# A change to a kernel

A Trainium2 kernel in raw Bass. Each change is traced through the code before it is run; then its result is given, and at the end why.

## The inputs

From the reference program:

~~~python
D_MODEL = 1024
BATCH = 1
SEQ = 512
DEPTH = 4
N_MIXERS = 3
HEAD_DIM = 64
N_HEADS = D_MODEL // HEAD_DIM
Q_BLOCK = 128
NSA_KV_GROUPS = 4
NSA_CMP_LEN = 32
NSA_CMP_STRIDE = 16
NSA_CMP_HIDDEN = 256
NSA_SEL_LEN = 64
NSA_TOP_N = 16
NSA_WINDOW = 512
NSA_IN_DIM = N_HEADS * HEAD_DIM + 6 * NSA_KV_GROUPS * HEAD_DIM + 3 * N_HEADS
SB_IN_DIM = 3 * N_HEADS * HEAD_DIM
SWA_KV_HEADS = 2
SWA_WINDOW = 128
SWA_IN_DIM = (N_HEADS + 2 * SWA_KV_HEADS) * HEAD_DIM
D_FF = 2816
CONV_WIDTH = 3
RMS_EPS = 1e-6
NEG_INF = -1e30
SEL_FORCE = 1e4
N_NSA_LAYERS = (DEPTH + 2) // 3
N_SB_LAYERS = (DEPTH + 1) // 3
N_SWA_LAYERS = DEPTH // 3
kernel_name = "hybrid_nsa_stickbreak_swasink_convffn"
_drawn_inputs = setup_inputs
def setup_inputs(seed: int = 0) -> dict:
    key = jax.random.key(seed)
    ks = jax.random.split(key, 20)
    f32 = jnp.float32
    hd = N_HEADS * HEAD_DIM
    def nrm(k, shape, fan_in):
        return jax.random.normal(k, shape, f32) * fan_in ** -0.5
    return {
        'x': jax.random.normal(ks[0], (BATCH, SEQ, D_MODEL), f32),
        'norm_g': 1.0 + 0.1 * jax.random.normal(ks[1], (DEPTH, 4, D_MODEL), f32),
        'nsa_w_in': nrm(ks[2], (N_NSA_LAYERS, D_MODEL, NSA_IN_DIM), D_MODEL),
        'nsa_cmp_pos': 0.1 * jax.random.normal(ks[3], (N_NSA_LAYERS, 2, NSA_CMP_LEN, HEAD_DIM), f32),
        'nsa_cmp_w1': nrm(ks[4], (N_NSA_LAYERS, 2, NSA_CMP_LEN * HEAD_DIM, NSA_CMP_HIDDEN), NSA_CMP_LEN * HEAD_DIM),
        'nsa_cmp_w2': nrm(ks[5], (N_NSA_LAYERS, 2, NSA_CMP_HIDDEN, HEAD_DIM), NSA_CMP_HIDDEN),
        'nsa_w_out': nrm(ks[6], (N_NSA_LAYERS, hd, D_MODEL), hd),
        'sb_w_in': nrm(ks[7], (N_SB_LAYERS, D_MODEL, SB_IN_DIM), D_MODEL),
        'sb_w_out': nrm(ks[8], (N_SB_LAYERS, hd, D_MODEL), hd),
        'swa_w_in': nrm(ks[9], (N_SWA_LAYERS, D_MODEL, SWA_IN_DIM), D_MODEL),
        'swa_sinks': 0.5 * jax.random.normal(ks[10], (N_SWA_LAYERS, N_HEADS), f32),
        'swa_w_out': nrm(ks[11], (N_SWA_LAYERS, hd, D_MODEL), hd),
        'ffn_w_up': nrm(ks[12], (DEPTH, D_MODEL, 2 * D_FF), D_MODEL),
        'ffn_conv_w': nrm(ks[13], (DEPTH, CONV_WIDTH, 2 * D_FF), CONV_WIDTH),
        'ffn_conv_b': 0.02 * jax.random.normal(ks[14], (DEPTH, 2 * D_FF), f32),
        'ffn_w_down': nrm(ks[15], (DEPTH, D_FF, D_MODEL), D_FF),
    }
def setup_inputs(seed=0):
    import zlib
    import numpy as np
    out = dict(_drawn_inputs(seed))
    spreads = {}
    factors = {}
    for name, (base, spread) in spreads.items():
        noise = np.random.default_rng([zlib.crc32(name.encode()), seed]).standard_normal(out[name].shape)
        drawn = base * np.exp(spread * noise) if base else spread * noise
        out[name] = jnp.asarray(drawn.astype(out[name].dtype))
    for name, factor in factors.items():
        out[name] = (out[name] * factor).astype(out[name].dtype)
    return out
~~~

## The kernel

This version passes the check below. Parts that the changes do not touch are left out, as marked.

~~~python
from contextlib import ExitStack
import numpy as np
import concourse.bass as bass
from concourse import mybir
F32 = mybir.dt.float32
F32R = mybir.dt.float32r
ALU = mybir.AluOpType
ACT = mybir.ActivationFunctionType
AX_X = mybir.AxisListType.X
P = 128
D = 1024
# ... lines 12 to 17 stand in the diff
G = 4
R = H // G
SG = 2
DFF = 2816
FC = DFF // P
CMP_LEN, CMP_STRIDE, CMP_HID = 32, 16, 256
# ... lines 24 to 29 left out
RING = 4
AHEAD = 3
UP_PANELS = FC // 2
UP_UNITS = 4 * UP_PANELS
DOWN_UNITS = FC
OUT_UNITS = 2 * DC // 2
# ... lines 36 to 42 left out
class Marks:
    def __init__(self, sem, start=0):
        self.sem, self.n, self.off, self.first = sem, start, None, start
    def then(self, ins):
        ins.then_inc(self.sem, 1)
        self.n += 1
        return self.n if self.off is None else self.off + self.n
# ... lines 50 to 59 left out
        self.kinds = kinds
        self.mix_u, self.out_u, self.up_u, self.down_u = [], [], [], []
        self.mix_p, self.out_p, self.up_p, self.down_p = [], [], [], []
# ... lines 63 to 79 left out
def hybrid_layers(nc, ins, out, kinds=KIND):
    plan = Plan(kinds)
    base0 = (nc.sbuf_base + 63) // 64 * 64
    with ExitStack() as ctx:
        def sem(name):
            return ctx.enter_context(nc.semaphore(name))
        K = 1024
        A_ = 96 * K
        T_ = 184 * K
        class Space:
            def __init__(self, start, end):
                self.at, self.end = start, end
            def __call__(self, name, shape, dt):
                size = int(np.prod(shape[1:])) * (2 if dt == mybir.dt.bfloat16 else 4)
                t = nc.alloc_sbuf_tensor_at(name, shape, dt, offset=base0 + self.at)
                self.at += (size + 31) // 32 * 32
                assert self.at <= self.end, (name, self.at, self.end)
                return t
        fixed = Space(0, A_)
        h = fixed("h", [P, DC, T], F32)
        xh = fixed("xh", [P, DC, T], F32R)
        xl = fixed("xl", [P, DC, T], F32R)
        w_raw = fixed("w_raw", [P, RING, 1024], F32)
        w_hi = fixed("w_hi", [P, RING, 1024], F32R)
        w_lo = fixed("w_lo", [P, RING, 1024], F32R)
        small = Space(T_, 208 * K - 128)
        ones = small("ones", [P, P], F32)
        norm_g = small("norm_g", [P, DEPTH * 4, DC], F32)
# ... lines 108 to 113 stand in the diff
        ffn_t = Space(t_start, t_start + 16 * K + 256)
        ident = Space(t_start + 16 * K + 256, small.end)("ident", [P, P], F32)
        xo = ffn_t("xo", [P, 4, T + 2], F32)
        cv = ffn_t("cv", [P, 4, T], F32)
        norm_t = Space(t_start, small.end)
        sq = norm_t("sq", [P, 4, T], F32)
        ss = norm_t("ss", [P, T], F32)
        rn = norm_t("rn", [P, T], F32)
        dh = norm_t("dh", [P, 2, T], F32)
        arena = Space(A_, T_)
        ah = arena("ah", [P, FC, T], F32R)
        al = arena("al", [P, FC, T], F32R)
        mix_u = Space(A_, T_)("mix_u", [P, DC, T], F32)
        ffn_u = Space(16 * K, 32 * K)("ffn_u", [P, DC, T], F32)
        psum = ctx.enter_context(nc.psum_tensor("psum", [P, 8, 512], F32))
        consts_landed = sem("consts_landed")
        conv_landed = sem("conv_landed")
        x_landed = [sem(f"x_landed{k}") for k in range(DC // 2)]
        raw_landed = [sem(f"raw_landed{k}") for k in range(RING)]
        hi_done = sem("hi_done")
        split_done = sem("split_done")
        bank_done = sem("bank_done")
        units_done = sem("units_done")
        evac_v = sem("evac_v")
        evac_s = sem("evac_s")
        ones_set = sem("ones_set")
        v_chain = sem("v_chain")
        s_chain = sem("s_chain")
        g_chain = sem("g_chain")
        sq_done = sem("sq_done")
# ... lines 144 to 151 stand in the diff
        sqh_done = sem("sqh_done")
        ssh_done = sem("ssh_done")
        rsum_done = sem("rsum_done")
        rsum_read = sem("rsum_read")
        rb_done = sem("rb_done")
        zeros_set = sem("zeros_set")
# ... lines 158 to 166 left out
        for kind in kinds:
# ... lines 168 to 170 left out
        def panel_free(pe, p, i=None, step=0):
            if p >= 2:
                pe.wait_ge(evac_v, at(i, step, v_after[p - 1]))
                if s_after[p - 1]:
                    pe.wait_ge(evac_s, s_after[p - 1])
        def bank(p, o):
            return psum[:, 4 * (p % 2) + o, :]
        def load_unit(sp, src, u, i=None):
            if u >= RING or i is not None:
                sp.wait_ge(split_done, at(i, 4, u - RING + 1))
            sp.dma_start(w_raw[:, u % RING, :], src).then_inc(raw_landed[u % RING], 16)
# ... lines 182 to 192 left out
        def split_hi(act, u, i=None):
            if u >= plan.units:
                return
            act.wait_ge(raw_landed[u % RING], at(i, 16, 16 * (u // RING + 1)))
            if u >= RING or i is not None:
                act.wait_ge(units_done, at(i, 4, u - RING + 1))
            nc.scalar.activation(w_hi[:, u % RING, :], w_raw[:, u % RING, :], ACT.Copy).then_inc(hi_done, 1)
        def split_lo(dve, u, i=None):
            if u >= plan.units:
                return
            dve.wait_ge(hi_done, at(i, 4, u + 1))
            nc.vector.tensor_tensor(w_lo[:, u % RING, :], w_raw[:, u % RING, :],
                                    w_hi[:, u % RING, :].bitcast(F32), ALU.subtract).then_inc(split_done, 1)
# ... lines 206 to 223 left out
        def unit_products(pe, p, u, xhi, xlo, first, last, i=None, between=None):
            pe.wait_ge(split_done, at(i, 4, u + 1))
            unit_matmuls(p, u, xhi, xlo, first, last, last, between)
        def unit_matmuls(p, u, xhi, xlo, first, last, by_bank, between=None):
            wh = w_hi[:, u % RING, :].rearrange("p (k o c) -> p k o c", k=2, c=P)
            wl = w_lo[:, u % RING, :].rearrange("p (k o c) -> p k o c", k=2, c=P)
            order = [(k, o) for o in range(4) for k in range(2)] if by_bank else [(k, o) for k in range(2) for o in range(4)]
            for k, o in order:
                if between and k == 0:
                    between(o)
                nc.tensor.matmul(bank(p, o), wh[:, k, o, :], xhi(k), start=(first and k == 0), stop=False)
                nc.tensor.matmul(bank(p, o), wl[:, k, o, :], xhi(k), start=False, stop=False)
                mm = nc.tensor.matmul(bank(p, o), wh[:, k, o, :], xlo(k), start=False, stop=(last and k == 1))
                if by_bank and k == 1 and o < 3:
                    mm.then_inc(bank_done, 1)
            mm.then_inc(units_done, 1)
        def first_panel(pe, p, u0, n):
            panel_free(pe, p)
            for j in range(4):
                u = u0 + j
                wh = w_hi[:, u % RING, :].rearrange("p (k o c) -> p k o c", k=2, c=P)
# ... lines 245 to 258 stand in the diff
            def sums_taken(o):
                if o == (2 if by_token else 3):
                    pe.wait_ge(rsum_read, n + 1)
            for j in range(4):
                pe.wait_ge(split_done, u0 + j + 1)
                unit_matmuls(p, u0 + j, lambda k: xh[:, 2 * j + k, :], lambda k: xl[:, 2 * j + k, :], j == 0, j == 3,
                             False) if j else first_by_bank(p, u0, sums_taken)
        def first_by_bank(p, u, before):
            wh = w_hi[:, u % RING, :].rearrange("p (k o c) -> p k o c", k=2, c=P)
            wl = w_lo[:, u % RING, :].rearrange("p (k o c) -> p k o c", k=2, c=P)
            for o in range(4):
                before(o)
                for k in range(2):
                    nc.tensor.matmul(bank(p, o), wh[:, k, o, :], xh[:, k, :], start=(k == 0), stop=False)
                    nc.tensor.matmul(bank(p, o), wl[:, k, o, :], xh[:, k, :], start=False, stop=False)
                    mm = nc.tensor.matmul(bank(p, o), wh[:, k, o, :], xl[:, k, :], start=False, stop=False)
            mm.then_inc(units_done, 1)
        def x_panel(pe, p, u0, n, i=None, step=0, turn=4, ready=None, output=False, before=None, between=None):
            panel_free(pe, p, i, step)
            for j in range(4):
# ... lines 279 to 282 left out
                pe.wait_ge(split_done, at(i, turn, pe_u + 1))
                unit_matmuls(p, pe_u, lambda k: xh[:, 2 * j + k, :], lambda k: xl[:, 2 * j + k, :], j == 0, j == 3,
                             output and j == 3, between if j == 3 else None)
        def pe_rsum(pe, n, p, by_token):
            pe.wait_ge(ssh_done, 8 * (n + 1))
            panel_free(pe, p)
            mm = nc.tensor.matmul(bank(p, 3), ones[:], ss[:], start=True, stop=True)
            if by_token:
                for t in range(TC):
                    mm = nc.tensor.matmul(bank(p, 2)[:, t:t + 1], ss[:, t * P:(t + 1) * P], ones[:, 0:1],
                                          start=(t == 0), stop=(t == TC - 1), skip_group_check=True)
            mm.then_inc(rsum_done, 1)
# ... lines 295 to 303 stand in the diff
        def pe_post(pe, s, p, o):
# ... lines 305 to 330 stand in the diff
            m = ch.then(nc.gpsimd.tensor_tensor(ss[:], sq[:, 0, :], sq[:, 1, :], ALU.add))
            pool.wait_ge(sq_done, 8 * s + 3)
            pool.wait_ge(g_chain, m)
            m = ch.then(nc.gpsimd.tensor_tensor(ss[:], ss[:], sq[:, 2, :], ALU.add))
            pool.wait_ge(sq_done, 8 * s + 4)
# ... lines 336 to 345 stand in the diff
                                               xh[:, c, :].bitcast(F32), ALU.mult, ALU.subtract).then_inc(x_ready, 1)
            if u is None:
                for c in range(DC):
                    dve.wait_ge(x_landed[c // 2], 16)
                    low(c)
# ... lines 351 to 384 stand in the diff
            for c in range(2, DC):
                pool.wait_ge(sqh_done, 8 * (s + 1) + c + 1)
                pool.wait_ge(ssh_done, 8 * (s + 1) + c)
                nc.gpsimd.tensor_tensor(ss[:], ss[:], sq[:, c % 4, :], ALU.add).then_inc(ssh_done, 1)
        def pe_ffn(pe, l, n):
            u0, p0 = plan.up_u[l], plan.up_p[l]
# ... lines 391 to 397 left out
            for half in range(2):
                d0, p = plan.down_u[l] + FC // 2 * half, plan.down_p[l] + half
                s = 2 * l + 1 if kinds[0] else l
                panel_free(pe, p)
                turns = (FC // 2 - 2) // 4
                def down_unit(k, i=None):
                    pe.wait_ge(a_ready, at(i, 8, FC * l + 2 * k + 2))
# ... lines 405 to 415 left out
        def act_ffn_panel(act, l, p, i, steps):
# ... lines 417 to 419 left out
            if 0 in steps:
                if i is None or p == 0:
                    act.wait_ge(conv_landed, 32 * (l + 1))
                for q in (0, 1, 2, 3):
# ... lines 424 to 426 left out
                    nc.scalar.activation(cv[:, o, :], xo[:, o, 2:T + 2], ACT.Identity, bias=conv_b[:, bass.ds(cc, 1)],
                                         scale=conv_w[:, 2, bass.ds(cc, 1)]).then_inc(tap_done, 1)
# ... lines 429 to 432 left out
            if 2 in steps:
                for a in range(2):
                    act.wait_ge(prod_done, n2 + (a + 1))
                    nc.scalar.activation(ah[:, bass.ds(col + a, 1), :], cv[:, 2 + a, :], ACT.Copy).then_inc(ah_done, 1)
        def dve_ffn_panel(dve, ch, l, p, i, steps):
# ... lines 438 to 441 left out
            if 0 in steps:
                dve.wait_ge(units_done, at(i, 8, plan.up_u[l] + 4 * (p + 1)))
                if l or p:
                    dve.wait_ge(conv_done, n4)
                for q in range(4):
# ... lines 447 to 449 left out
                    nc.vector.tensor_tensor(xo[:, o, 2:T + 2], bank(pp, o), rb[:], ALU.mult).then_inc(xo_done, 1)
                dve.wait_ge(xo_done, n4 + 4)
                dve.sem_inc(evac_v, 1)
            for a in range(2):
                if 1 + a in steps:
# ... lines 455 to 460 left out
                    for o, m in zip((a, 2 + a), marks):
                        cc = col + (a + FC * (o // 2))
                        dve.wait_ge(v_chain, m)
                        nc.vector.scalar_tensor_tensor(
                            cv[:, o, :], xo[:, o, 0:T], conv_w[:, 0, bass.ds(cc, 1)], cv[:, o, :], ALU.mult, ALU.add).then_inc(conv_done, 1)
# ... lines 466 to 470 left out
        def pool_ffn(pool, l):
            with pool.Fori(0, UP_PANELS) as i:
                for a in range(2):
                    pool.wait_ge(silu_done, i * 2 + (2 * UP_PANELS * l + a + 1))
                    pool.wait_ge(conv_done, i * 4 + (4 * UP_PANELS * l + 2 * a + 2))
                    nc.gpsimd.tensor_tensor(cv[:, 2 + a, :], cv[:, a, :], cv[:, 2 + a, :], ALU.mult).then_inc(prod_done, 1)
        def act_ffn(act, ch, l, n, s):
# ... lines 478 to 490 left out
            d0 = plan.down_u[l]
# ... lines 492 to 496 left out
        def split_hi8(act, u, i):
            act.wait_ge(raw_landed[u % RING], i * 32 + 16 * (u // RING + 1))
            act.wait_ge(units_done, i * 8 + (u - RING + 1))
            nc.scalar.activation(w_hi[:, u % RING, :], w_raw[:, u % RING, :], ACT.Copy).then_inc(hi_done, 1)
        def split_lo8(dve, u, i):
            dve.wait_ge(hi_done, i * 8 + (u + 1))
            nc.vector.tensor_tensor(w_lo[:, u % RING, :], w_raw[:, u % RING, :],
                                    w_hi[:, u % RING, :].bitcast(F32), ALU.subtract).then_inc(split_done, 1)
        def dve_ffn(dve, ch, l, n, s):
            u0 = plan.up_u[l]
# ... lines 507 to 512 left out
            with dve.Fori(0, (UP_PANELS - 1) // 2) as i:
                ch.enter(i, 8)
                for k in range(2):
                    for j in range(4):
                        c = u0 + 4 * (k + 1) + j + AHEAD
                        split_lo8(dve, c, i)
                        dve_ffn_panel(dve, ch, l, k, i, (j,))
            ch.leave((UP_PANELS - 1) // 2)
# ... lines 521 to 530 stand in the diff
        slopes = tail(2048, "slopes", [P, H])
        sinks = tail(2112, "sinks", [P, H])
        mins = tail(2176, "mins", [P, 32])
        rsums = tail(2304, "rsums", [P, 32])
        coef = tail(2432, "coef", [P, 2, TC])
        esink = tail(2720, "esink", [P, 2, TC])
        neg_sinks = tail(2752, "neg_sinks", [P, H])
        soft = Space(t_start, t_start + 16 * K + 256)
# ... lines 539 to 542 left out
        stats = Space(tb_at, soft.end)("stats", [P, 4, TC, H], F32)
        ns = Space(A_, T_)
# ... lines 545 to 662 left out
        def sp_mixer(sp, l, kind):
# ... lines 664 to 667 left out
            if l:
                sp.wait_ge(units_done, plan.mix_u[l])
            if kind == "nsa":
                for dst, src in ((gw, "nsa_gw"), (w2k, "nsa_w2k"), (w2v, "nsa_w2v"), (pos, "nsa_pos")):
                    sp.dma_start(dst[:], ins[src][j]).then_inc(mix_landed, 16)
                for dst, src in ((dcm, "dcm"), (seen, "seen"), (dist, "dist"), (slopes, "slopes"), (sinks, "sinks")):
                    sp.dma_start(dst[:], ins[src]).then_inc(mix_landed, 16)
# ... lines 675 to 685 left out
        def kv_panel(pe, p, us, js=range(4)):
            if 0 in js:
                panel_free(pe, p)
            for j in js:
                u = us[j]
                pe.wait_ge(split_done, u + 1)
                wh = w_hi[:, u % RING, :].rearrange("p (k c) -> p k c", k=2)
                wl = w_lo[:, u % RING, :].rearrange("p (k c) -> p k c", k=2)
                for k in range(2):
# ... lines 695 to 698 left out
                    for t in range(TC):
                        tok = slice(t * P, (t + 1) * P)
                        mm = three(bank(p, 2 + t // 2)[:, 256 * (t % 2):256 * (t % 2) + 256], xh[:, c, tok], xl[:, c, tok],
                                   wh[:, k, 256:512], wl[:, k, 256:512], c == 0 and t % 2 == 0, c == DC - 1,
                                   skip_group_check=True)
                mm.then_inc(units_done, 1)
        def act_k(act, l, b, c0, n_o, rep=1):
            for o in range(n_o):
                act.wait_ge(kt_done, kc_before[l] + c0 + o + 1)
                for a in range(2):
                    g = 2 * o + a
                    src = ktmp[64 * a:64 * a + 64, o, :].unsqueeze(1).to_broadcast([64, rep, T])
                    for e in (a, 1 - a):
                        nc.scalar.activation(kh[b][64 * e:64 * e + 64, g * rep:(g + 1) * rep, :], src, ACT.Copy).then_inc(kh_done, 1)
        def dve_k_low(dve, ch, l, b, c0, n_o, rep=1):
# ... lines 714 to 757 left out
        def heads_loop(engine, ahead, turn, late=None):
# ... lines 759 to 764 left out
        def pe_attention(pe, l, kind):
# ... lines 766 to 784 left out
            def turn(it, more):
# ... lines 786 to 793 left out
                def values(s):
# ... lines 795 to 799 left out
                    for j in range(nk):
                        mm = nc.tensor.matmul(psum[:, 6 + job % 2, i * DH:(i + 1) * DH], pt[:, s % 2, j * P:(j + 1) * P],
                                              vt[b][:, k0 + j, bass.ds(it * DH, DH)], start=(j == 0), stop=(j == nk - 1),
                                              skip_group_check=True)
# ... lines 804 to 816 left out
        def dve_attention(dve, ch, l, kind, late=None):
# ... lines 818 to 826 left out
            def biased(it, s):
# ... lines 828 to 835 left out
                bias = tb[:, r % 2, T - nk * P:T] if kind == "nsa" else tb[:, r % 2, 2 * P - nk * P:2 * P]
                c = 4 * job + i
                dve.sem_inc(v_passed, 1)
                x = nc.vector.tensor_tensor_reduce(out=sp_[:, s % 4, 0:nk * P], in0=psum[:, s % 4, 0:nk * P], in1=bias,
                                                   scale=1.0, scalar=3e38, op0=ALU.add, op1=ALU.min,
# ... lines 841 to 850 left out
            def turn(it, more):
                def output(job, steps):
# ... lines 853 to 868 left out
                    if 3 in steps:
# ... lines 870 to 873 left out
                        if kind == "nsa":
                            dve.wait_ge(oa_done, it * (n // 4) + (OM_FREE + oa0 + job - 1))
                            nc.vector.tensor_tensor(om[:, job % 2, :, :], bk, bc, ALU.mult).then_inc(om_done, 1)
                        else:
                            nc.vector.tensor_tensor(ot[:, :, bass.ds((it * R + r) * DH, DH)], bk, bc, ALU.mult).then_inc(om_done, 1)
# ... lines 879 to 911 left out
        def act_attention(act, l, kind, late=None):
# ... lines 913 to 916 left out
            def queries(it, r):
# ... lines 918 to 921 left out
                nc.scalar.activation(qs[s_, r % 2, :], qt[s_, bass.ds(it * 2 + r // 2, 1), :], ACT.Copy).then_inc(qh_done, 1)
            def turn(it, more):
                def exps(s):
# ... lines 925 to 931 left out
                    nc.scalar.activation(sp_[:, s % 4, 0:nk * P], sp_[:, s % 4, 0:nk * P], ACT.Exp, scale=-1.0,
                                         bias=mins[:, c:c + 1], accum_out=rsums[:, c:c + 1]).then_inc(exp_done, 1)
                    if kind == "swa" and i == 0:
                        act.wait_ge(om_done, it * (n // 4) + (OM_FREE + j0 + job - 1))
                        nc.scalar.activation(esink[:, job % 2, :], mins[:, 4 * job:4 * job + 4], ACT.Exp, scale=1.0,
                                             bias=esink_bias(it, r)).then_inc(es_done, 1)
                def copy(s):
# ... lines 939 to 941 left out
                    nc.scalar.activation(pt[:, 1, 0:nk * P], psum[:, 5, 0:nk * P], ACT.Copy).then_inc(pts_done, 1)
# ... lines 943 to 957 left out
        def pool_attention(pool, l, kind):
# ... lines 959 to 962 left out
            def table(it, r):
                if r >= 2:
                    pool.wait_ge(sm_done, it * n + (s0 + 4 * nb * (r - 1)))
                pool.sem_inc(g_passed, 1)
                nc.gpsimd.tensor_tensor(tb[:, r % 2, 0:w], dist[:, 0:w],
                                        slopes[:, bass.ds(it * R + r, 1)].to_broadcast([P, w]), ALU.mult).then_inc(tb_done, 1)
            def turn(it, more):
                def add(job):
# ... lines 971 to 975 left out
                    pool.sem_inc(g_passed, 1)
                    nc.gpsimd.tensor_tensor(dst, dst, om[:, job % 2, :, :], ALU.add).then_inc(oa_done, 1)
# ... lines 978 to 995 left out
        def act_turn_o(act, l, p):
            for c in range(DC):
                act.wait_ge(ott_done, 8 * l + c + 1)
                nc.scalar.activation(xh[:, c, :], bank(p + 1, c % 4), ACT.Copy).then_inc(oh_done, 1)
        def dve_turn_o(dve, l, p):
            for c in range(DC):
                dve.wait_ge(oh_done, 8 * l + c + 1)
                nc.vector.tensor_tensor(xl[:, c, :], bank(p + 1, c % 4), xh[:, c, :].bitcast(F32), ALU.subtract).then_inc(o_ready, 1)
        def pe_out(pe, l, src):
            p, u = plan.out_p[l], plan.out_u[l]
            def turn_next(j):
                if j in (1, 2):
                    pe_turn_o(pe, l, src, p, (2 * j + 2, 2 * j + 3))
            pe_turn_o(pe, l, src, p, range(4))
# ... lines 1010 to 1012 left out
        def act_out(act, l):
            u = plan.out_u[l]
            split_his(act, u, 6)
            act_squares(act, 2 * l, 0, plan.out_p[l], u + 4)
            split_his(act, u + 6, 2)
            act_squares(act, 2 * l, 1, plan.out_p[l] + 1, u + 8)
            split_hi(act, u + 8 + AHEAD)
# ... lines 1020 to 1029 stand in the diff
            first_panel(pe, p0, u0, n)
            pe_rsum(pe, n, p0 + 1, True)
            after_rsum(pe, p0 + 1, u0 + 4, n, True)
            panel_free(pe, A)
            pe.wait_ge(gw_ready, k + 1)
            for c in range(DC):
                mm = three(bank(A, 3)[0:48, :], gwh[:, c, :], gwl[:, c, :], xh[:, c, :], xl[:, c, :], c == 0, c == DC - 1)
            mm.then_inc(gate_sum, 1)
            def hidden(j):
# ... lines 1039 to 1041 left out
                pe.wait_ge(split_done, u + 1)
                for q in range(4):
                    m, cols = 4 * (j % 4) + q, slice(CMP_HID * q, CMP_HID * (q + 1))
# ... lines 1045 to 1048 left out
            def queries(j):
# ... lines 1050 to 1052 left out
                pe.wait_ge(split_done, u + 1)
# ... lines 1054 to 1058 left out
            def cmp_scores(half):
                for i in (2 * half, 2 * half + 1):
                    for hp in range(H // 2):
                        mm = nc.tensor.matmul(bank(C, i)[:, 2 * NB * hp:2 * NB * (hp + 1)], qt[:, hp, i * P:(i + 1) * P],
                                              ck[:, 2 * hp // R, :, :].rearrange("p a n -> p (a n)"), start=True, stop=True,
                                              skip_group_check=True)
# ... lines 1065 to 1139 left out
        def act_nsa(act, ch, l):
# ... lines 1141 to 1144 left out
            nc.scalar.activation(gwh[:], gw[:], ACT.Copy).then_inc(gw_hi, 1)
            split_his(act, u0 + 4, 2)
            for c in range(2):
                act.wait_ge(xcf_done, 2 * k + c + 1)
                nc.scalar.activation(xch[c][:], xcf[c][:], ACT.Copy).then_inc(xch_done, 1)
# ... lines 1150 to 1153 left out
            act.wait_ge(s_chain, m)
            act.sem_inc(gates_done, 1)
# ... lines 1156 to 1159 left out
            act.wait_ge(s_chain, m)
            act.sem_inc(evac_s, 1)
            act.sem_inc(hb_done, 1)
            nc.scalar.preload_act_table_set(LN_EXP)
            split_his(act, u0 + 19, 5)
            def exps(half):
                act.wait_ge(ca_done, 2 * k + half + 1)
                v = sp_[:, 2 * half:2 * half + 2, :]
                nc.scalar.activation(v, v, ACT.Exp, scale=-1.0).then_inc(ce_done, 1)
            def mixed(i):
# ... lines 1170 to 1172 left out
                act.wait_ge(s_chain, m)
                act.sem_inc(co_ready, 1)
# ... lines 1175 to 1188 left out
        def dve_nsa(dve, ch, l):
# ... lines 1190 to 1207 left out
            for c in range(2):
                for g in range(G):
                    for half in range(2):
                        src = strided(u2, c, g, 8 * half)
# ... lines 1212 to 1343 left out
        def act_swa(act, ch, l):
# ... lines 1345 to 1349 left out
            for t in range(TC):
                for g in range(SG):
                    src = bank(p0 + 1, 1)[:, t * P + g * DH:t * P + (g + 1) * DH]
# ... lines 1353 to 1459 left out
        def act_sb(act, ch, l):
# ... lines 1461 to 1464 left out
            def values(half):
                act.wait_ge(units_done, u0 + 20 + 4 * half)
                for t in range(TC):
                    m = ch.then(nc.scalar.activation(sv_t[:, t, 512 * half:512 * half + 512], bank(p0 + 4 + half, t), ACT.Copy,
                                                     scale=rt[:, t:t + 1]))
                act.wait_ge(s_chain, m)
                act.sem_inc(evac_s, 1)
                act.sem_inc(v_ready, 1)
# ... lines 1473 to 1476 left out
            def sigmoids(s):
# ... lines 1478 to 1480 left out
                nc.scalar.activation(keep[:, s % 4, :], psum[:, s % 4, :], ACT.Sigmoid, scale=-1.0).then_inc(keep_done, 1)
# ... lines 1482 to 1484 left out
            def copy(s):
# ... lines 1486 to 1488 left out
                nc.scalar.activation(wt[:, s % 4, :], psum[:, 4 + s % 2, :], ACT.Copy).then_inc(wt_done, 1)
            def output(c):
                act.wait_ge(spv_done, n0 + 10 * (c // 2) + 9 + c % 2)
                pair = so_t[:, :, 4 * (c // 2) * DH:4 * (c // 2 + 1) * DH].rearrange("p t (e q d) -> p e q t d", e=2, q=2)
                nc.scalar.activation(pair[:, :, c % 2, :, :], psum[:, 6 + c % 2, :].rearrange("p (e t d) -> p e t d", e=2, d=DH),
                                     ACT.Copy).then_inc(so_done, 1)
# ... lines 1495 to 1512 left out
        def dve_sb(dve, ch, l):
# ... lines 1514 to 1527 left out
            def sticks(s):
                buf, parts = left[2 * (0, 1, 0, 1, 2)[s // 2 % 5] + s % 2], sb_tile(s)
                dve.wait_ge(keep_done, n0 + s + 1)
                for q, (e, i, at_) in enumerate(parts):
                    n = (i + 1) * P
                    lo = at_ + q
# ... lines 1534 to 1536 left out
                dve.wait_ge(v_chain, m)
# ... lines 1538 to 1561 left out
        def _(sp):
            sp.dma_start(norm_g[:], ins["norm_g"]).then_inc(consts_landed, 16)
            sp.dma_start(ident[:], ins["ident"]).then_inc(consts_landed, 16)
            for k in range(DC // 2):
                sp.dma_start(h[:, 2 * k:2 * k + 2, :], ins["x"][:, 2 * k:2 * k + 2, :]).then_inc(x_landed[k], 16)
# ... lines 1567 to 1577 left out
            last = per * len(kinds) - 1
            for c in range(DC):
                sp.wait_ge(h_done, 8 * last + c + 1)
                sp.dma_start(out[:, c, :], h[:, c, :]).then_inc(out_landed, 16)
            sp.wait_ge(out_landed, 16 * DC)
        @block.tensor
        def _(pe):
            pe.sem_inc(pv_done, 1)
            pe.wait_ge(ones_set, 1)
# ... lines 1587 to 1591 left out
        def _(act):
            ch = Marks(s_chain)
            nc.scalar.preload_act_table_set(LN_EXP)
            act.wait_ge(ones_set, 1)
            act.wait_ge(consts_landed, 32)
            act_update(act, -1, 0, True)
            for l, kind in enumerate(kinds):
                last = l == len(kinds) - 1
                if kind:
                    act_mixer(act, ch, l, kind)
                    act_rn(act, ch, 2 * l, plan.out_p[l] + 1)
                    act_update(act, 2 * l, 4 * l + 2)
                s = per * l + per - 1
                act_ffn(act, ch, l, s, s)
                act_rn(act, ch, s, plan.down_p[l] + 1)
                if not last:
                    act_update(act, s, 4 * l + 4)
        @block.vector
        def _(dve):
# ... lines 1611 to 1626 stand in the diff
            pool.sem_inc(oa_done, OM_FREE)
            pool_h_squares(pool, -1)
            for l, kind in enumerate(kinds):
                last = l == len(kinds) - 1
                if kind:
                    pool_mixer(pool, ch, l, kind)
# ... lines 1633 to 1637 left out
                if not last:
# ... lines 1639 to 1642 left out
def layout(x, norm_g, nsa_w_in, nsa_cmp_pos, nsa_cmp_w1, nsa_cmp_w2, nsa_w_out, sb_w_in, sb_w_out,
# ... lines 1644 to 1692 left out
def kernel(**inputs):
# ... lines 1694 to 1699 left out
    ins = {k: nc.dram_tensor(k, v.shape, mybir.dt.from_np(v.dtype), kind="ExternalInput").ap() for k, v in arrays.items()}
# ... lines 1701 to 1705 left out
~~~

## The check

Each version is built for the chip and then run in the instruction-level simulator with its race detector on. The run must end, and the outputs must be finite and agree with the reference within bounds. A version can fail by a data race, a semaphore race, a deadlock, NaN or inf, wrong values, a read of memory that it has not written, or a refusal by the build. The simulator fills memory that was never written with NaN and refuses most reads of bytes that still belong to an earlier tile.

## Change 1, to the kernel above

~~~diff
--- before.py
+++ after.py
@@ -12,6 +12,7 @@
 T = 512
 DC = D // P
 TC = T // P
+TH = T // 2
 DEPTH = 4
 H = 16
 DH = 64
@@ -108,6 +109,7 @@
         conv_w = small("conv_w", [P, 3, 2 * FC], F32)
         conv_b = small("conv_b", [P, 2 * FC], F32)
         eps = small("eps", [P, 1], F32)
+        gg = small("gg", [P, 2 * DEPTH - 1], F32)
         rt = small("rt", [P, TC], F32)
         rb = small("rb", [P, T], F32)
         t_start = small.at
@@ -144,8 +146,11 @@
         ss_done = sem("ss_done")
         ssum_done = sem("ssum_done")
         r_done = sem("r_done")
+        sqa_done = sem("sqa_done")
+        hg_done = sem("hg_done")
+        xa_done = sem("xa_done")
+        gg_done = sem("gg_done")
         u_done = sem("u_done")
-        dh_done = sem("dh_done")
         h_done = sem("h_done")
         xh_done = sem("xh_done")
         x_ready = sem("x_ready")
@@ -245,14 +250,22 @@
                 wl = w_lo[:, u % RING, :].rearrange("p (k o c) -> p k o c", k=2, c=P)
                 for k in range(2):
                     c = 2 * j + k
-                    pe.wait_ge(xh_done, 8 * n + c + 1)
-                    pe.wait_ge(split_done, u + 1)
-                    for o in range(4):
-                        nc.tensor.matmul(bank(p, o), wh[:, k, o, :], xh[:, c, :], start=(c == 0), stop=False)
-                        nc.tensor.matmul(bank(p, o), wl[:, k, o, :], xh[:, c, :], start=False, stop=False)
+                    parts = [(0, T)] if c or n == 0 else [(0, TH), (TH, T)]
+                    for lo, hi in parts:
+                        if hi < T:
+                            pe.wait_ge(xa_done, n)
+                        else:
+                            pe.wait_ge(xh_done, 8 * n + c + 1)
+                        pe.wait_ge(split_done, u + 1)
+                        for o in range(4):
+                            nc.tensor.matmul(bank(p, o)[:, lo:hi], wh[:, k, o, :], xh[:, c, lo:hi], start=(c == 0 and lo == 0), stop=False,
+                                             skip_group_check=True)
+                            nc.tensor.matmul(bank(p, o)[:, lo:hi], wl[:, k, o, :], xh[:, c, lo:hi], start=False, stop=False,
+                                             skip_group_check=True)
                     pe.wait_ge(x_ready, 8 * n + c + 1)
                     for o in range(4):
-                        mm = nc.tensor.matmul(bank(p, o), wh[:, k, o, :], xl[:, c, :], start=False, stop=(c == DC - 1))
+                        mm = nc.tensor.matmul(bank(p, o), wh[:, k, o, :], xl[:, c, :], start=False, stop=(c == DC - 1),
+                                              skip_group_check=True)
                 mm.then_inc(units_done, 1)
         def after_rsum(pe, p, u0, n, by_token):
             panel_free(pe, p)
@@ -295,9 +308,9 @@
         def act_rb(act, ch, n, p, by_token):
             act.wait_ge(rsum_done, n + 1)
             if by_token:
-                act.wait_ge(s_chain, ch.then(nc.scalar.activation(rt[:], bank(p, 2)[:, 0:TC], ACT.Ln, bias=eps[:], scale=1.0 / D)))
+                act.wait_ge(s_chain, ch.then(nc.scalar.activation(rt[:], bank(p, 2)[:, 0:TC], ACT.Ln, bias=eps[:])))
                 nc.scalar.activation(rt[:], rt[:], ACT.Exp, scale=-0.5)
-            a = nc.scalar.activation(rb[:], bank(p, 3), ACT.Ln, bias=eps[:], scale=1.0 / D)
+            a = nc.scalar.activation(rb[:], bank(p, 3), ACT.Ln, bias=eps[:])
             a.then_inc(rsum_read, 1)
             act.wait_ge(rsum_read, n + 1)
             nc.scalar.activation(rb[:], rb[:], ACT.Exp, scale=-0.5).then_inc(rb_done, 1)
@@ -305,26 +318,39 @@
             if o == 2:
                 panel_free(pe, p + 1)
                 pe.wait_ge(ss_done, s + 1)
-                nc.tensor.matmul(bank(p + 1, 3), ones[:], ss[:], start=True, stop=False)
+                for a in range(2):
+                    nc.tensor.matmul(mean_half(p, a), ones[:], ss[:, TH * a:TH * a + TH], start=True, stop=False)
             for c in ((), (), (0,), (1,), (2, 3))[o]:
-                pe.wait_ge(sq_done, 8 * s + 5 + c)
-                mm = nc.tensor.matmul(bank(p + 1, 3), ones[:], sq[:, c, :], start=False, stop=(c == 3))
-            if o == 4:
-                mm.then_inc(ssum_done, 1)
+                for a in range(2):
+                    if c == 3 and a == 0:
+                        pe.wait_ge(sqa_done, s + 1)
+                    else:
+                        pe.wait_ge(sq_done, 8 * s + 5 + c)
+                    mm = nc.tensor.matmul(mean_half(p, a), ones[:], sq[:, c, TH * a:TH * a + TH], start=False, stop=(c == 3))
+                    if c == 3:
+                        mm.then_inc(ssum_done, 1)
+        def mean_half(p, a):
+            return bank(p + 1, 3 - a)[:, 0:TH]
         def act_squares(act, s, half, p, u_end):
             if half:
                 act.wait_ge(ss_done, s + 1)
+                if s < 2 * len(kinds) - 1:
+                    nc.scalar.activation(dh[:, 1, :], h[:, 0, :], ACT.Copy, scale=norm_g[:, 2 * s + 2, 0:1]).then_inc(hg_done, 1)
             for o in range(4):
                 if o < 3:
                     act.wait_ge(bank_done, 6 * s + 3 * half + o + 1)
                 else:
                     act.wait_ge(units_done, u_end)
-                nc.scalar.activation(sq[:, o, :], bank(p, o), ACT.Square).then_inc(sq_done, 1)
-        def dve_take_u(dve, s, p, half, u):
+                if half and o == 3:
+                    nc.scalar.activation(sq[:, 3, 0:TH], bank(p, 3)[:, 0:TH], ACT.Square).then_inc(sqa_done, 1)
+                    nc.scalar.activation(sq[:, 3, TH:T], bank(p, 3)[:, TH:T], ACT.Square).then_inc(sq_done, 1)
+                else:
+                    nc.scalar.activation(sq[:, o, :], bank(p, o), ACT.Square).then_inc(sq_done, 1)
+        def dve_take_u(dve, s, p, u):
             for o in range(4):
-                dve.wait_ge(sq_done, 8 * s + 4 * half + o + 1)
-                nc.vector.tensor_copy(u[:, 4 * half + o, :], bank(p, o)).then_inc(u_done, 1)
-            dve.wait_ge(u_done, 8 * s + 4 * half + 4)
+                dve.wait_ge(sq_done, 8 * s + o + 1)
+                nc.vector.tensor_copy(u[:, o, :], bank(p, o)).then_inc(u_done, 1)
+            dve.wait_ge(u_done, 4 * s + 4)
             dve.sem_inc(evac_v, 1)
         def pool_sum_squares(pool, ch, s):
             pool.wait_ge(sq_done, 8 * s + 2)
@@ -336,10 +362,12 @@
             pool.wait_ge(g_chain, m)
             nc.gpsimd.tensor_tensor(ss[:], ss[:], sq[:, 3, :], ALU.add).then_inc(ss_done, 1)
         def act_rn(act, ch, s, p):
-            act.wait_ge(ssum_done, s + 1)
-            act.wait_ge(s_chain, ch.then(nc.scalar.activation(rn[:], bank(p + 1, 3), ACT.Ln, bias=eps[:], scale=1.0 / D)))
-            nc.scalar.activation(rn[:], rn[:], ACT.Exp, scale=-0.5).then_inc(r_done, 1)
-        def dve_update(dve, s, u, g_post, g_pre):
+            for a in range(2):
+                half = slice(TH * a, TH * a + TH)
+                act.wait_ge(ssum_done, 2 * s + a + 1)
+                act.wait_ge(s_chain, ch.then(nc.scalar.activation(rn[:, half], mean_half(p, a), ACT.Ln, bias=eps[:])))
+                nc.scalar.activation(rn[:, half], rn[:, half], ACT.Exp, scale=-0.5).then_inc(r_done, 1)
+        def dve_update(dve, ch, s, u, p, u_split, g_post, g_pre):
             def low(c):
                 dve.wait_ge(xh_done, 8 * (s + 1) + c + 1)
                 nc.vector.scalar_tensor_tensor(xl[:, c, :], h[:, c, :], norm_g[:, g_pre, c:c + 1],
@@ -351,34 +379,71 @@
                     if c % 2:
                         split_lo(dve, c // 2)
                 return
-            dve.wait_ge(r_done, s + 1)
-            for c in range(DC):
-                if c >= 2:
-                    dve.wait_ge(h_done, 8 * s + c - 1)
-                nc.vector.scalar_tensor_tensor(dh[:, c % 2, :], u[:, c, :], norm_g[:, g_post, c:c + 1],
-                                               rn[:], ALU.mult, ALU.mult).then_inc(dh_done, 1)
-                if c and g_pre is not None:
-                    dve.wait_ge(h_done, 8 * s + c)
-                    low(c - 1)
-                dve.wait_ge(dh_done, 8 * s + c + 1)
-                nc.vector.tensor_tensor(h[:, c, :], h[:, c, :], dh[:, c % 2, :], ALU.add).then_inc(h_done, 1)
-            if g_pre is not None:
+            def update(c):
+                if c < 4:
+                    src, d = u[:, c, :], dh[:, c % 2, :]
+                else:
+                    src = d = bank(p, c - 4)
+                dve.wait_ge(v_chain, ch.then(nc.vector.scalar_tensor_tensor(d, src, norm_g[:, g_post, c:c + 1], rn[:], ALU.mult, ALU.mult)))
+                nc.vector.tensor_tensor(h[:, c, :], h[:, c, :], d, ALU.add).then_inc(h_done, 1)
+            for a in range(2):
+                half = slice(TH * a, TH * a + TH)
+                dve.wait_ge(r_done, 2 * s + a + 1)
+                if g_pre is not None:
+                    dve.wait_ge(v_chain, ch.then(nc.vector.scalar_tensor_tensor(dh[:, 0, half], u[:, 0, half], gg[:, s:s + 1], rn[:, half],
+                                                                                ALU.mult, ALU.mult)))
+                    dve.wait_ge(hg_done, s + 1)
+                    x = nc.vector.tensor_tensor(xh[:, 0, half], dh[:, 0, half], dh[:, 1, half], ALU.add)
+                    if a == 0:
+                        x.then_inc(xa_done, 1)
+                    else:
+                        x.then_inc(xh_done, 1)
+            if g_pre is None:
+                for c in range(DC):
+                    if c >= 2:
+                        dve.wait_ge(h_done, 8 * s + c - 1)
+                    update(c)
                 dve.wait_ge(h_done, 8 * s + DC)
-                low(DC - 1)
+                dve.sem_inc(evac_v, 1)
+                return
+            dve.wait_ge(xh_done, 8 * (s + 1) + 1)
+            update(1)
+            update(0)
+            dve.wait_ge(h_done, 8 * s + 2)
+            low(0)
+            low(1)
+            for c in range(2, DC):
+                update(c)
+                if c == 4:
+                    split_lo(dve, u_split)
+                dve.wait_ge(h_done, 8 * s + c + 1)
+                low(c)
+            dve.sem_inc(evac_v, 1)
         def act_update(act, s, g_pre, first_units=False):
-            for c in range(DC):
-                if s < 0:
-                    act.wait_ge(x_landed[c // 2], 16)
-                else:
-                    act.wait_ge(h_done, 8 * s + c + 1)
+            def high(c):
                 nc.scalar.activation(xh[:, c, :], h[:, c, :], ACT.Copy, scale=norm_g[:, g_pre, c:c + 1]).then_inc(xh_done, 1)
+            def square(c):
                 if c >= 4:
                     act.wait_ge(ssh_done, 8 * (s + 1) + c - 3)
-                elif s >= 0:
-                    act.wait_ge(ssum_done, s + 1)
                 nc.scalar.activation(sq[:, c % 4, :], h[:, c, :], ACT.Square).then_inc(sqh_done, 1)
-                if first_units and c % 2:
-                    split_hi(act, c // 2)
+            if s < 0:
+                for c in range(DC):
+                    act.wait_ge(x_landed[c // 2], 16)
+                    high(c)
+                    square(c)
+                    if first_units and c % 2:
+                        split_hi(act, c // 2)
+                return
+            act.wait_ge(xh_done, 8 * (s + 1) + 1)
+            act.wait_ge(h_done, 8 * s + 1)
+            high(1)
+            act.wait_ge(h_done, 8 * s + 2)
+            square(0)
+            square(1)
+            for c in range(2, DC):
+                act.wait_ge(h_done, 8 * s + c + 1)
+                high(c)
+                square(c)
         def pool_h_squares(pool, s):
             pool.wait_ge(sqh_done, 8 * (s + 1) + 4)
             nc.gpsimd.tensor_tensor(ss[:], sq[:, 0, :], sq[:, 1, :], ALU.add).then_inc(ssh_done, 2)
@@ -521,10 +586,8 @@
             dve_ffn_panel(dve, ch, l, UP_PANELS - 1, None, (0, 1, 2, 3))
             d0 = plan.down_u[l]
             split_los(dve, d0, FC // 2 + 2)
-            dve_take_u(dve, s, plan.down_p[l], 0, ffn_u)
+            dve_take_u(dve, s, plan.down_p[l], ffn_u)
             split_los(dve, d0 + FC // 2 + 2, FC // 2 - 2)
-            dve_take_u(dve, s, plan.down_p[l] + 1, 1, ffn_u)
-            split_lo(dve, d0 + FC + AHEAD)
         def tail(off, name, shape, dt=F32):
             return Space(t_start + 16 * K + 256 + 512 + off, small.end)(name, shape, dt)
         dist = tail(0, "dist", [P, T])
@@ -1020,10 +1083,8 @@
         def dve_out(dve, l):
             u = plan.out_u[l]
             split_los(dve, u, 6)
-            dve_take_u(dve, 2 * l, plan.out_p[l], 0, mix_u)
+            dve_take_u(dve, 2 * l, plan.out_p[l], mix_u)
             split_los(dve, u + 6, 2)
-            dve_take_u(dve, 2 * l, plan.out_p[l] + 1, 1, mix_u)
-            split_lo(dve, u + 8 + AHEAD)
         def pe_nsa(pe, l):
             k, n, u0, p0 = nsa_before[l], 2 * l, plan.mix_u[l], plan.mix_p[l]
             A, B, S, C, W = p0 + 2, p0 + 3, p0 + 4, p0 + 5, p0 + 6
@@ -1611,16 +1672,20 @@
             ch = Marks(v_chain)
             dve.sem_inc(om_done, OM_FREE)
             nc.vector.memset(eps[:], EPS)
-            nc.vector.memset(ones[:], 1.0).then_inc(ones_set, 1)
-            dve_update(dve, -1, None, None, 0)
+            nc.vector.memset(ones[:], 1.0 / D).then_inc(ones_set, 1)
+            dve.wait_ge(consts_landed, 32)
+            nc.vector.tensor_tensor(gg[:], norm_g[:, 1:15:2, 0:1].rearrange("p s o -> p (s o)"),
+                                    norm_g[:, 2:16:2, 0:1].rearrange("p s o -> p (s o)"), ALU.mult).then_inc(gg_done, 1)
+            dve.wait_ge(gg_done, 1)
+            dve_update(dve, ch, -1, None, None, None, None, 0)
             for l, kind in enumerate(kinds):
                 last = l == len(kinds) - 1
                 if kind:
                     dve_mixer(dve, ch, l, kind)
-                    dve_update(dve, 2 * l, mix_u, 4 * l + 1, 4 * l + 2)
+                    dve_update(dve, ch, 2 * l, mix_u, plan.out_p[l] + 1, plan.up_u[l] + AHEAD, 4 * l + 1, 4 * l + 2)
                 s = per * l + per - 1
                 dve_ffn(dve, ch, l, s, s)
-                dve_update(dve, s, ffn_u, 4 * l + 3, None if last else 4 * l + 4)
+                dve_update(dve, ch, s, ffn_u, plan.down_p[l] + 1, plan.down_u[l] + FC + AHEAD, 4 * l + 3, None if last else 4 * l + 4)
         @block.gpsimd
         def _(pool):
             ch = Marks(g_chain)
~~~

### Trace

1. The diff, hunk by hunk.
- `TH = 256`.
- `gg [P, 7]` enters `small`, so `t_start` moves by 32 bytes.
- Semaphores `sqa_done`, `hg_done`, `xa_done`, `gg_done` arrive and `dh_done` leaves.
- `first_panel`: chunk 0 goes in two column halves, the first gated by `xa_done`.
- `act_rb`: the scale 1/D is dropped.
- `pe_post`: the mean is split over `bank(p+1,3)` and `bank(p+1,2)`, 256 columns each, with two `ssum_done`.
- `act_squares`: writes `dh[:,1,:]` and splits square 3.
- `dve_take_u`: first half only; `u_done` counts 4 per s.
- `act_rn`: two halves, two `r_done`.
- `dve_update`: early `xh[:,0,:]` on DVE, chunks 4 to 7 straight from PSUM, order 1, 0, 2 and up, `evac_v` at its end.
- `act_update`: starts at chunk 1.
- The callers lose the second `dve_take_u` and one `split_lo`, which moves to c == 4.
- `ones` becomes 1/D, and `gg` is computed.

2. Space. `small` holds ones 512, norm_g 512, conv_w 544, conv_b 192, eps 32, gg 32, rt 32 and rb 2048, in all 3904 bytes. The furthest printed tail is neg_sinks: 3904 + 16640 + 512 + 2752 + 64 = 23872. The limit is 24576 - 128 = 24448, so it fits.

3. Is `gg` right? `1:15:2` gives 1, 3, ..., 13 and `2:16:2` gives 2, 4, ..., 14, seven columns each. Column s is g[2s+1]·g[2s+2]. For s = 2l that is 4l+1 and 4l+2, and for s = 2l+1 it is 4l+3 and 4l+4. `consts_landed` 32 precedes the read, and `gg_done` is waited on. Correct.

4. Scaling. 1/1024 is exact in fp32, and both `pe_rsum` uses of `ones` feed an Ln that lost its scale. The mean matmuls do likewise. Other readers of `ones` in left-out lines cannot be judged.

5. Accumulation bits in `first_panel`. The start matmul covers columns 0:256 and clears the whole bank's bits. The hi part has start=False with bits clear, so its first product overwrites and the next adds. For banks 2 and 3, which held the mean, the start clears those bits too. The values come out right.

6. Operands of `update(c)` for c ≥ 4. `scalar_tensor_tensor(bank, bank, g, rn)` has one PSUM tensor input and an fp32 output. The add takes h from SBUF and one PSUM input. The Trainium skill (PSUM) allows one PSUM tensor input for VectorE. Bank contents stay until `evac_v` at the end, and `panel_free` for the next panel of that parity needs that count. Legal.

7. `dh` and `hg_done`. ACT writes `dh[:,1,:]` at t_start + 14K, over part of `cv[:,3,:]`. Could a reader of cv remain? It follows `ss_done`, thus all four first-half squares, thus the last first-half down unit. That unit waited for `a_ready` over all 22 chunks. No printed cv reader remains. Its h input was last written before `h_done` waits that ACT already passed.

8. `sq` reuse. ACT squares h into `sq[:,0]` without its old `ssum_done` wait. `act_rn` on the same queue waited for 2s+2, set by the last mean matmul, and matmuls complete in order. That removed wait is covered.

9. Who reads the mean while the next panel starts? At s = 0, p = out_p+1: a=0 lies in `bank(p+1,3)` and a=1 in `bank(p+1,2)`. ACT runs Ln(a=0), Exp(a=0) with `r_done` = 1, then waits `ssum_done` ≥ 2 and runs Ln(a=1), reading bank(p+1,2). DVE, on `r_done` ≥ 1, forms dh, waits `hg_done` ≥ 1, an older ACT instruction, and the add raises `xa_done` to 1. PE in `first_panel` with n = 1 does `pe.wait_ge(xa_done, n)` and then writes `bank(p, o)[:, 0:256]` for o = 0..3.

10. Is PE's panel the one at p+1? The Plan lines are left out. The second half of u now stays in panel p's banks until `evac_v` at the update's end. An early start is only possible in the other parity, which is p+1. `pe_rsum` on p0+1 then waits in `panel_free` for exactly that evacuation. So the first panel lands on the four banks that hold both means.

11. Does anything put ACT's Ln(a=1) before PE's o = 2 matmul? `xa_done` descends from `r_done` 1, which precedes Ln(a=1). `ssum_done` 2 orders only PE before ACT. `split_done` for u0 was raised earlier, and the panel's `evac_v` and `evac_s` counts are older. `xh_done` 8n+1, which does descend from `r_done` 2, is waited on only for the hi half. Before the change, PE waited for `xh_done`, behind h_done and r_done. So a PE write of bank 2 and an ACT read of the same columns stand unordered. The PSUM page says two engines on one bank and quadrant at once raise a collision. Bank 3 is ordered by `r_done` 1.

12. Does early `xh[:,0]` disturb u? `h` takes 0 to 16K and `xh` takes 16K to 32K; `ffn_u = Space(16 * K, 32 * K)` is the same memory. At s = 1 the DVE add writes `xh[:,0,half]`, which overwrites `ffn_u[:,0,half]`. `update(0)` later reads `u[:, 0, :]`, now holding x. h[:,0] receives x·g·rn instead of u·g·rn, and `low(0)` carries the error into xl. `mix_u` lies in the arena, so s = 0 is free of this. Chunk 1 is safe, because `high(1)` follows its h_done.

13. Counts. `h_done` goes 1 for chunk 1, 2 for chunk 0, and c+1 after. ACT waits accordingly. `xh_done` is raised by DVE for chunk 0 and only then by ACT, which waits 8(s+1)+1 first. `split_lo(u_split)` needs `hi_done` at up_u+3, which needs units_done up_u, already reached. No deadlock is seen.

14. Weighing. Two faults stand. The ffn_u overwrite is certain on every schedule. The unordered bank 2 pair of steps 9 to 11 is already present at the first post-mixer update, and a detector that follows semaphore order would stop there during the run. The forecast is a data race first, with wrong values as the close alternative.

Verdict before the run: it fails with a data race (chance of passing: 3 in 100).

### Result

The version failed with a data race.

~~~text
PsumBankConflict: PSUM bank conflict (core 0): PE WRITE(psum) and the earlier Activation READ(psum) both use PSUM bank 2, partitions 0-31, and nothing orders them: the earlier instruction is Activation instruction #332 and engine PE is only synchronized with Activation instructions through #331.
Prior Instruction I-14411 : ACT Activation wait:S[ssum_done]>=2 out=[dt.float32@rn_68_set+256:[[512, 128], [1, 256]]] in=[dt.float32@psum_set+1024:[[4096, 128], [1, 256]], dt.float32@eps_59_set:[[1, 128], [1, 1]], 1, 0] func=ActivationFunctionType.Ln  update:S[s_chain]++1
Current Instruction I-3566 :  PE Matmult out=[dt.float32@psum_set+1024:[[4096, 128], [1, 256]]] in=[dt.float32r@xh_50_set:[[4096, 128], [1, 256]], dt.float32r@w_hi_53_set+256:[[4096, 128], [1, 128]]] start_tensor_calc=True stop_tensor_calc=False tile_size=(128, 128) tile_position=(0, 0) 
~~~

## Trying a fix

Steps 9 to 11: the message's ACT read of bank 2 awaits `ssum_done` 2; the PE write has only `xa_done` behind it. `r_done` 2n must precede PE's o = 2, leaving banks 0 and 1 early. Step 12's `ffn_u` overlap needs four chunks over `xh` 4 to 7.

~~~diff
--- before.py
+++ after.py
@@ -127,5 +127,5 @@
         al = arena("al", [P, FC, T], F32R)
         mix_u = Space(A_, T_)("mix_u", [P, DC, T], F32)
-        ffn_u = Space(16 * K, 32 * K)("ffn_u", [P, DC, T], F32)
+        ffn_u = Space(24 * K, 32 * K)("ffn_u", [P, 4, T], F32)
         psum = ctx.enter_context(nc.psum_tensor("psum", [P, 8, 512], F32))
         consts_landed = sem("consts_landed")
@@ -259,4 +259,6 @@
                         pe.wait_ge(split_done, u + 1)
                         for o in range(4):
+                            if hi < T and o == 2:
+                                pe.wait_ge(r_done, 2 * n)
                             nc.tensor.matmul(bank(p, o)[:, lo:hi], wh[:, k, o, :], xh[:, c, lo:hi], start=(c == 0 and lo == 0), stop=False,
                                              skip_group_check=True)
~~~

`r_done` 2n comes from the second Exp, behind Ln on bank 2, and needs no later PE work. `ffn_u` fills exactly 8K; `high(4)`, its first overwriter, waits until `update(3)` has read the last u chunk. The risks are left-out readers of `ones` or of upper `ffn_u` chunks, and later mixers whose first PE use or buffers under `dh` are not printed. Passing is more likely than not. Chance of passing: 80 in 100.

The patched version passed the check.

The run confirms that the two hunks together pass; neither was tested alone, and the patched version was not run on a chip. The patch cures the fault by a real wait. "Only `xa_done`" is too narrow: `panel_free` and `split_done` also precede the write, but both are older. The low-half products of bank 3 now wait too, and lose that overlap; by the printed lines, swapping the halves in `mean_half` and waiting at o = 3 would hold back bank 3 alone.

## Why change 1 failed

Rule, from the message and the Trainium skill's PSUM page: two engines on one bank and quadrant must be ordered. A wait on the first half's result does not cover the read of the second half's bank. A chip run (not run) could be harmed: collision error 1004 and wrong reads, or the mean overwritten before Ln reads it. The old kernel gated PE on `xh_done`, reached only after the `r_done` that followed the whole Ln.

The trace in hindsight. The forecast was right, and for the right cause: steps 9 to 11 decided it.

Step 13 is false in one number: "`split_lo(u_split)` needs `hi_done` at up_u+3". The unit is up_u+3, but `dve.wait_ge(hi_done, at(i, 4, u + 1))` makes the wait up_u+4. Nothing rests on it.

Step 10 inferred the panel parity because the Plan lines are left out; the message settles it, since both accesses use bank 2.

Step 12's second fault stands in the code, but no run reached it. The patched version lacks it: `ffn_u` now takes 24K to 32K, the bytes of `xh` chunks 4 to 7, so the early write at 16K misses it. Step 4's doubt about other readers of `ones` is settled by the patched version: it leaves `ones` at 1/D, does not touch the left-out lines, and its outputs agree with the reference.

To carry over. When a result is split in halves and the consumer is released after the first, list every PSUM bank the consumer writes and check that every read still pending on such a bank is ordered before the write, by a wait of its own or by one that already follows from it. Also check that the early output does not alias a source that is read later.
